# A change to a kernel

A Trainium2 kernel in Tile for eight cores. Each change is traced through the code before it is run; then its result is given, and at the end why.

## The inputs

From the reference program:

~~~python
D_MODEL = 2048
BATCH = 1
SEQ = 256
DEPTH = 1
CHUNK = 64
N_META = 16
ATT_HEADS = 16
ATT_HEAD_DIM = 128
ATT_WIDTH = ATT_HEADS * ATT_HEAD_DIM
CONV_WIDTH = D_MODEL
CONV_GROUPS = 16
CONV_K = 3
Q_BLOCK = 128
EPS = 1e-6
_IN_SIZES = (ATT_WIDTH, ATT_WIDTH, ATT_WIDTH, ATT_HEADS, ATT_WIDTH,
             CONV_WIDTH, CONV_WIDTH, CONV_WIDTH, CONV_WIDTH, D_MODEL, D_MODEL)
N_IN = 4 * ATT_WIDTH + ATT_HEADS + 4 * CONV_WIDTH + 2 * D_MODEL
kernel_name = "fox_shortconv_gated_hybrid_block"
_drawn_inputs = setup_float32
def setup_float32(seed: int = 0) -> dict:
    key = jax.random.key(0)
    ks = jax.random.split(key, 11)
    f32 = jnp.float32
    x = jax.random.normal(ks[0], (BATCH, SEQ, D_MODEL), f32)
    meta_tokens = jax.random.normal(ks[1], (N_META, D_MODEL), f32)
    norm_gain = 1.0 + 0.01 * jax.random.normal(ks[2], (DEPTH, D_MODEL), f32)
    w_in = jax.random.normal(ks[3], (DEPTH, D_MODEL, N_IN), f32) * D_MODEL ** -0.5
    b_f = (jnp.linspace(1.0, 6.0, ATT_HEADS, dtype=f32)[None, :]
           + 0.1 * jax.random.normal(ks[4], (DEPTH, ATT_HEADS), f32))
    conv_w = jax.random.normal(ks[5], (DEPTH, CONV_K, CONV_WIDTH), f32) * CONV_K ** -0.5
    w_att_o = jax.random.normal(ks[6], (DEPTH, ATT_WIDTH, D_MODEL), f32) * ATT_WIDTH ** -0.5
    w_conv_o = jax.random.normal(ks[7], (DEPTH, CONV_WIDTH, D_MODEL), f32) * CONV_WIDTH ** -0.5
    w_out = jax.random.normal(ks[8], (DEPTH, D_MODEL, D_MODEL), f32) * D_MODEL ** -0.5
    final_gain = 1.0 + 0.01 * jax.random.normal(ks[9], (D_MODEL,), f32)
    return {"x": x, "meta_tokens": meta_tokens, "norm_gain": norm_gain, "w_in": w_in,
            "b_f": b_f, "conv_w": conv_w, "w_att_o": w_att_o, "w_conv_o": w_conv_o,
            "w_out": w_out, "final_gain": final_gain}
def setup_float32(seed=0):
    import zlib
    import numpy as np
    out = dict(_drawn_inputs(seed))
    spreads = {}
    factors = {}
    for name, (base, spread) in spreads.items():
        noise = np.random.default_rng([zlib.crc32(name.encode()), seed]).standard_normal(out[name].shape)
        drawn = base * np.exp(spread * noise) if base else spread * noise
        out[name] = __import__('jax').numpy.asarray(drawn.astype(out[name].dtype))
    for name, factor in factors.items():
        out[name] = (out[name] * factor).astype(out[name].dtype)
    return out
def setup_inputs():
    return {k: jnp.asarray(v).astype(jnp.bfloat16) for k, v in setup_float32(0).items()}
~~~

## The kernel

This version passes the check below.

~~~python
import concourse.bass as bass
from concourse import mybir
from concourse.masks import make_causal_mask, make_identity, make_upper_triangular
AF = mybir.ActivationFunctionType
ALU = mybir.AluOpType
BF = mybir.dt.bfloat16
F32 = mybir.dt.float32
AX = mybir.AxisListType
D = 2048
KB = 16
NM = 16
L = 256
T = NM + L
EPS = 1e-6
OFF = dict(q=0, k=2048, v=4096, f=6144, z=6160, u=8208, gb=10256, gc=12304, zc=14352, ma=16400, mc=18448)
def input_shard_spec():
    r8 = ("core_a", "core_b", "hbm")
    return {
        "b_f": (None, r8),
        "conv_w": (None, None, r8),
        "w_att_o": (None, None, r8),
        "w_conv_o": (None, None, r8),
        "w_out": (None, None, r8),
        "final_gain": (r8,),
    }
def kernel(tc, ins, outs):
    nc = tc.nc
    ALL = [list(range(8))]
    out = outs[0]
    pid = nc.sync.partition_id()
    with (
        tc.sbuf_pool(name="const", bufs=1) as cp,
        tc.sbuf_pool(name="wts", bufs=1) as wp,
        tc.sbuf_pool(name="act", bufs=1) as ap_,
        tc.sbuf_pool(name="tmp", bufs=2) as tp,
        tc.psum_pool(name="psp", bufs=4) as psp,
        tc.psum_pool(name="psa", bufs=2) as psa,
        tc.psum_pool(name="pst", bufs=2) as pst,
    ):
        x = ins["x"]
        xr = ap_.tile([128, 2, D], BF, name="xr")
        mr = ap_.tile([NM, D], BF, name="mr")
        gc_rows = cp.tile([22, 128], BF, name="gc_rows")
        nc.scalar.dma_start(out=gc_rows[0:16, :], in_=ins["norm_gain"][0].rearrange("(a b) -> a b", b=128))
        nc.scalar.dma_start(out=gc_rows[16:22, :], in_=ins["conv_w"][0].rearrange("j (a b) -> (j a) b", b=128))
        for c in range(4):
            s = bass.ts(c, 512)
            nc.scalar.dma_start(out=xr[:, :, s], in_=x[0, :, s].rearrange("(t p) d -> p t d", p=128))
            if c == 0:
                nc.scalar.dma_start(out=mr[:], in_=ins["meta_tokens"][:, :])
        bfb = cp.tile([128, 2], BF, name="bfb")
        fgb = cp.tile([128, 256], BF, name="fgb")
        nc.gpsimd.dma_start(out=bfb[:], in_=ins["b_f"][0:1, :].to_broadcast([128, 2]))
        nc.gpsimd.dma_start(out=fgb[:], in_=ins["final_gain"][:].unsqueeze(0).to_broadcast([128, 256]))
        W = {}
        win = ins["w_in"][0].rearrange("(k p) n -> p k n", p=128)
        def load_w(key, n=256):
            ts_ = []
            for h in range(2):
                t = wp.tile([128, 8, n], BF, name=f"w_{key}{h}")
                step = 256 if n == 256 else 2
                nc.sync.dma_start(out=t[:], in_=win[:, 8 * h : 8 * h + 8, bass.ds(pid * step + OFF[key], n)])
                ts_.append(t)
            W[key] = ts_
        def load_o(key, src):
            ts_ = []
            v = src[0].rearrange("(k p) n -> p k n", p=128)
            for h in range(2):
                t = wp.tile([128, 8, 256], BF, name=f"w_{key}{h}")
                nc.sync.dma_start(out=t[:], in_=v[:, 8 * h : 8 * h + 8, :])
                ts_.append(t)
            W[key] = ts_
        load_w("v")
        with nc.allow_non_contiguous_dma(reason="two forget columns"):
            load_w("f", 2)
        for key in ("q", "k", "z", "u", "gc", "gb", "zc", "ma", "mc"):
            load_w(key)
        load_o("ao", ins["w_att_o"])
        load_o("co", ins["w_conv_o"])
        load_o("wo", ins["w_out"])
        xres = ap_.tile([128, 2, 256], BF, name="xres")
        nc.sync.dma_start(out=xres[:], in_=x[0, :, bass.ds(pid * 256, 256)].rearrange("(t p) d -> p t d", p=128))
        def wk(key, kb):
            return W[key][kb // 8][:, kb % 8, :]
        ident = cp.tile([128, 128], BF, name="ident")
        make_identity(nc, ident[:])
        maskneg = cp.tile([128, 128], BF, name="maskneg")
        make_causal_mask(nc, maskneg[:], mask_val=-1e30)
        tri = cp.tile([128, 256], BF, name="tri")
        nc.vector.memset(tri[:, 128:256], 1.0)
        make_upper_triangular(nc, tri[:, 0:128], val=1.0, diag=True)
        trim = cp.tile([NM, T], BF, name="trim")
        nc.vector.memset(trim[:, NM:T], 1.0)
        make_upper_triangular(nc, trim[:, 0:NM], val=1.0, diag=True)
        onesf = cp.tile([128, 128], F32, name="onesf")
        nc.vector.memset(onesf[:], 1.0)
        identf = cp.tile([128, 128], F32, name="identf")
        nc.vector.tensor_copy(out=identf[:], in_=ident[:])
        mhalf = cp.tile([128, 1], F32, name="mhalf")
        nc.vector.memset(mhalf[:], -0.5)
        gps = pst.tile([128, 22], BF, name="tr")
        nc.tensor.transpose(gps[:], gc_rows[:], ident[0:22, 0:22])
        gcv = cp.tile([128, 22], F32, name="gcv")
        nc.vector.tensor_copy(out=gcv[:], in_=gps[:])
        hT = ap_.tile([128, KB, T], BF, name="hT")
        for kb in range(KB):
            ps = psp.tile([128, T], BF, name="proj")
            c = bass.ts(kb, 128)
            nc.tensor.transpose(ps[:, NM : NM + 128], xr[:, 0, c], ident[:])
            nc.tensor.transpose(ps[:, NM + 128 : T], xr[:, 1, c], ident[:])
            nc.tensor.transpose(ps[:, 0:NM], mr[:, c], ident[0:NM, 0:NM])
            if kb % 3 == 2:
                nc.scalar.activation(hT[:, kb, :], ps[:], AF.Copy, scale=gcv[:, kb : kb + 1])
            else:
                nc.vector.tensor_scalar(out=hT[:, kb, :], in0=ps[:], scalar1=gcv[:, kb : kb + 1], scalar2=None, op0=ALU.mult)
        rows = [(mr[:], NM), (xr[:, 0, :], 128), (xr[:, 1, :], 128)]
        TOK = [(0, NM), (NM, 128), (NM + 128, 128)]
        rs = []
        junk_t = cp.tile([128, D], BF, name="sqj")
        bps = psa.tile([128, T], F32, name="att")
        for i, (src, n) in enumerate(rows):
            junk = junk_t[0:n, :]
            ss = cp.tile([n, 1], F32, name=f"ss{i}")
            nc.scalar.activation(junk, src, AF.Square, accum_out=ss[:])
            ms = cp.tile([n, 1], F32, name=f"ms{i}")
            nc.vector.tensor_scalar(out=ms[:], in0=ss[:], scalar1=1.0 / D, scalar2=EPS, op0=ALU.mult, op1=ALU.add)
            r = cp.tile([n, 1], F32, name=f"rs{i}")
            nc.gpsimd.tensor_tensor(out=r[:], in0=ms[:], in1=mhalf[0:n, :], op=ALU.pow)
            rs.append(r)
            dg = cp.tile([n, n], F32, name=f"dg{i}")
            nc.vector.tensor_scalar(out=dg[:], in0=identf[0:n, 0:n], scalar1=r[:], scalar2=None, op0=ALU.mult)
            o_, n_ = TOK[i]
            nc.tensor.matmul(bps[:, o_ : o_ + n_], lhsT=onesf[0:n, :], rhs=dg[:], start=True, stop=True)
        rsb = cp.tile([128, T], F32, name="rsb")
        nc.vector.tensor_copy(out=rsb[:], in_=bps[:])
        rsb2 = cp.tile([128, T], F32, name="rsb2")
        nc.vector.tensor_tensor(out=rsb2[:], in0=rsb[:], in1=rsb[:], op=ALU.mult)
        vs = []
        nlf = []
        for i, (o_, n) in enumerate(TOK):
            ps = psp.tile([n, 258], F32, name="proj")
            for kb in range(KB):
                nc.tensor.matmul(ps[:, 0:256], lhsT=hT[:, kb, o_ : o_ + n], rhs=wk("v", kb), start=(kb == 0), stop=False, skip_group_check=True)
                nc.tensor.matmul(ps[:, 256:258], lhsT=hT[:, kb, o_ : o_ + n], rhs=wk("f", kb), start=False, stop=(kb == KB - 1), skip_group_check=True)
            v = ap_.tile([n, 256], BF, name=f"v{i}")
            nc.scalar.activation(v[:], ps[:, 0:256], AF.Copy, scale=rs[i][:])
            vs.append(v)
            fl = cp.tile([n, 2], F32, name=f"fl{i}")
            nc.vector.scalar_tensor_tensor(out=fl[:], in0=ps[:, 256:258], scalar=rs[i][:], in1=bfb[0:n, :], op0=ALU.mult, op1=ALU.add)
            ab = cp.tile([n, 2], F32, name=f"ab{i}")
            nc.scalar.activation(ab[:], fl[:], AF.Abs)
            ex = cp.tile([n, 2], F32, name=f"ex{i}")
            nc.scalar.activation(ex[:], ab[:], AF.Exp, scale=-1.0)
            lnv = cp.tile([n, 2], F32, name=f"lnv{i}")
            nc.scalar.activation(lnv[:], ex[:], AF.Ln, bias=1.0)
            mx = cp.tile([n, 2], F32, name=f"mx{i}")
            nc.vector.tensor_scalar(out=mx[:], in0=fl[:], scalar1=-1.0, scalar2=0.0, op0=ALU.mult, op1=ALU.max)
            nl = cp.tile([n, 2], F32, name=f"nl{i}")
            nc.vector.tensor_tensor(out=nl[:], in0=mx[:], in1=lnv[:], op=ALU.add)
            hi = cp.tile([n, 2], BF, name=f"hi{i}")
            nc.vector.tensor_copy(out=hi[:], in_=nl[:])
            lo = cp.tile([n, 2], BF, name=f"lo{i}")
            nc.vector.tensor_tensor(out=lo[:], in0=nl[:], in1=hi[:], op=ALU.subtract)
            hib = cp.tile([n, 2, 128], BF, name=f"hib{i}")
            nc.vector.tensor_copy(out=hib[:], in_=hi[:].unsqueeze(2).to_broadcast([n, 2, 128]))
            lob = cp.tile([n, 2, 128], BF, name=f"lob{i}")
            nc.vector.tensor_copy(out=lob[:], in_=lo[:].unsqueeze(2).to_broadcast([n, 2, 128]))
            nlf.append((hib, lob))
        def proj(key, j, lo, n):
            ps = psp.tile([128, n], F32, name="proj")
            for kb in range(KB):
                nc.tensor.matmul(ps[:], lhsT=wk(key, kb)[:, bass.ts(j, 128)], rhs=hT[:, kb, lo : lo + n], start=(kb == 0), stop=(kb == KB - 1))
            return ps
        qT = ap_.tile([128, 2, L], BF, name="qT")
        kT = ap_.tile([128, 2, T], BF, name="kT")
        for j in range(2):
            ps = proj("q", j, NM, L)
            nc.vector.scalar_tensor_tensor(out=qT[:, j, :], in0=ps[:], scalar=128.0 ** -0.5, in1=rsb[:, NM:T], op0=ALU.mult, op1=ALU.mult)
        for j in range(2):
            ps = proj("k", j, 0, T)
            nc.vector.tensor_tensor(out=kT[:, j, :], in0=ps[:], in1=rsb[:], op=ALU.mult)
        probs = {}
        for h in range(2):
            for qt in range(2):
                kn = NM + 128 * (qt + 1)
                s = psa.tile([128, T], F32, name="att")
                nc.tensor.matmul(s[:, 0:kn], lhsT=qT[:, h, bass.ts(qt, 128)], rhs=kT[:, h, 0:kn], start=True, stop=False, skip_group_check=True)
                for part in range(2):
                    nc.tensor.matmul(s[:, 0:kn], lhsT=nlf[0][part][:, h, :], rhs=trim[:, 0:kn], start=False, stop=False, skip_group_check=True)
                    nc.tensor.matmul(s[:, NM:kn], lhsT=nlf[1][part][:, h, :], rhs=tri[:, 0 : kn - NM], start=False, stop=False, skip_group_check=True)
                    if qt == 1:
                        nc.tensor.matmul(s[:, NM + 128 : kn], lhsT=nlf[2][part][:, h, :], rhs=tri[:, 0:128], start=False, stop=False, skip_group_check=True)
                nc.tensor.matmul(s[:, kn - 128 : kn], lhsT=ident[:], rhs=maskneg[:], start=False, stop=True, skip_group_check=True)
                nm = tp.tile([128, 1], F32, name="nm")
                nc.vector.tensor_reduce(out=nm[:], in_=s[:, 0:kn], op=ALU.max, axis=AX.X, negate=True)
                p = tp.tile([128, T], BF, name="p")
                sm = tp.tile([128, 1], F32, name="sm")
                nc.scalar.activation(p[:, 0:kn], s[:, 0:kn], AF.Exp, bias=nm[:], accum_out=sm[:])
                ri = tp.tile([128, 1], F32, name="ri")
                nc.vector.reciprocal(out=ri[:], in_=sm[:])
                pn = ap_.tile([128, T], BF, name=f"pn{h}{qt}")
                nc.vector.tensor_scalar(out=pn[:, 0:kn], in0=p[:, 0:kn], scalar1=ri[:], scalar2=None, op0=ALU.mult)
                probs[h, qt] = pn
        oT = ap_.tile([128, 2, L], BF, name="oT")
        for h in range(2):
            for qt in range(2):
                pn = probs[h, qt]
                nk = qt + 2
                tps = pst.tile([128, 3, 128], BF, name="tr")
                for i in range(nk):
                    o_, n = TOK[i]
                    nc.tensor.transpose(tps[0:n, i, :], pn[:, o_ : o_ + n], ident[:])
                pT = tp.tile([128, 3, 128], BF, name="pT")
                nc.vector.tensor_copy(out=pT[0:NM, 0, :], in_=tps[0:NM, 0, :])
                nc.vector.tensor_copy(out=pT[:, 1:nk, :], in_=tps[:, 1:nk, :])
                ops = psa.tile([128, 128], F32, name="att")
                for i in range(nk):
                    o_, n = TOK[i]
                    nc.tensor.matmul(ops[:], lhsT=vs[i][:, bass.ts(h, 128)], rhs=pT[0:n, i, :], start=(i == 0), stop=(i == nk - 1))
                nc.scalar.activation(oT[:, h, bass.ts(qt, 128)], ops[:], AF.Copy)
        a_mine = ap_.tile([128, 2, L], BF, name="a_mine")
        c_mine = ap_.tile([128, 2, L], BF, name="c_mine")
        a_all = ap_.tile([128, 8, 2, L], BF, name="a_all")
        c_all = ap_.tile([128, 8, 2, L], BF, name="c_all")
        m_mine = [ap_.tile([128, 2, 128], BF, name=f"m_mine{t}") for t in range(2)]
        m_all = [ap_.tile([128, 8, 2, 128], BF, name=f"m_all{t}") for t in range(2)]
        o_mine = [ap_.tile([128, 258], BF, name=f"o_mine{t}") for t in range(2)]
        o_all = [ap_.tile([128, 8, 258], BF, name=f"o_all{t}") for t in range(2)]
        with tc.collective(
            replica_groups=ALL,
            shared_outs=[a_all[:], c_all[:]] + [t[:] for t in m_all] + [t[:] for t in o_all],
            sems=6,
        ) as cc:
            def gather(slot, every, mine, pat):
                inc = cc.remote_dma_broadcast_einops(every, mine, remote_sem=cc.sems[slot], repeat=pat)
                cc.wait_inc(cc.sems[slot], inc, acquire=[every])
            def silu_gate(ps, o_):
                zs = tp.tile([128, L], F32, name="zs", tag="f32t", bufs=10)
                nc.vector.tensor_tensor(out=zs[:], in0=ps[:], in1=rsb[:, NM:T], op=ALU.mult)
                sg = tp.tile([128, L], F32, name="sg", tag="f32t", bufs=10)
                nc.scalar.activation(sg[:], zs[:], AF.Sigmoid)
                gz = tp.tile([128, L], F32, name="gz", tag="f32t", bufs=10)
                nc.vector.tensor_tensor(out=gz[:], in0=zs[:], in1=sg[:], op=ALU.mult)
                nc.vector.tensor_tensor(out=o_[0], in0=o_[1], in1=gz[:], op=ALU.mult)
            for j in range(2):
                ps = proj("z", j, NM, L)
                silu_gate(ps, (a_mine[:, j, :], oT[:, j, :]))
            gather(0, a_all[:], a_mine[:], "R p j t -> S p R j t")
            for j in range(2):
                pu = proj("u", j, NM - 2, L + 2)
                pg = proj("gc", j, NM - 2, L + 2)
                t1 = tp.tile([128, L + 2], F32, name="t1", tag="f32t", bufs=10)
                nc.vector.tensor_tensor(out=t1[:], in0=pu[:], in1=rsb2[:, NM - 2 : T], op=ALU.mult)
                cu = tp.tile([128, L + 2], F32, name="cu", tag="f32t", bufs=10)
                nc.vector.tensor_tensor(out=cu[:], in0=pg[:], in1=t1[:], op=ALU.mult)
                cw = [gcv[:, 16 + 2 * i + j : 17 + 2 * i + j] for i in range(3)]
                acc = tp.tile([128, L], F32, name="acc", tag="f32t", bufs=10)
                nc.vector.tensor_scalar(out=acc[:], in0=cu[:, 0:L], scalar1=cw[0], scalar2=None, op0=ALU.mult)
                acc2 = tp.tile([128, L], F32, name="acc2", tag="f32t", bufs=10)
                nc.vector.scalar_tensor_tensor(out=acc2[:], in0=cu[:, 1 : L + 1], scalar=cw[1], in1=acc[:], op0=ALU.mult, op1=ALU.add)
                acc3 = tp.tile([128, L], F32, name="acc3", tag="f32t", bufs=10)
                nc.vector.scalar_tensor_tensor(out=acc3[:], in0=cu[:, 2 : L + 2], scalar=cw[2], in1=acc2[:], op0=ALU.mult, op1=ALU.add)
                acc4 = tp.tile([128, L], F32, name="acc4", tag="f32t", bufs=10)
                nc.vector.tensor_tensor(out=acc4[:], in0=acc3[:], in1=rsb[:, NM:T], op=ALU.mult)
                pb = proj("gb", j, NM, L)
                acc5 = tp.tile([128, L], F32, name="acc5", tag="f32t", bufs=10)
                nc.vector.tensor_tensor(out=acc5[:], in0=pb[:], in1=acc4[:], op=ALU.mult)
                pz = proj("zc", j, NM, L)
                silu_gate(pz, (c_mine[:, j, :], acc5[:]))
            gather(1, c_all[:], c_mine[:], "R p j t -> S p R j t")
            sgm = {}
            for key in ("ma", "mc"):
                for j in range(2):
                    ps = proj(key, j, NM, L)
                    zs = tp.tile([128, L], F32, name="zs", tag="f32t", bufs=10)
                    nc.vector.tensor_tensor(out=zs[:], in0=ps[:], in1=rsb[:, NM:T], op=ALU.mult)
                    sg = ap_.tile([128, L], F32, name=f"sg_{key}{j}")
                    nc.scalar.activation(sg[:], zs[:], AF.Sigmoid)
                    sgm[key, j] = sg
            def branch(key, every, j, t):
                ps = psp.tile([128, 128], F32, name="proj")
                for kb in range(KB):
                    nc.tensor.matmul(ps[:], lhsT=wk(key, kb)[:, bass.ts(j, 128)], rhs=every[:, kb // 2, kb % 2, bass.ts(t, 128)], start=(kb == 0), stop=(kb == KB - 1))
                return ps
            for t in range(2):
                ts_ = bass.ts(t, 128)
                yas = []
                for j in range(2):
                    ya = branch("ao", a_all, j, t)
                    y1 = tp.tile([128, 128], F32, name="y1")
                    nc.vector.tensor_tensor(out=y1[:], in0=ya[:], in1=sgm["ma", j][:, ts_], op=ALU.mult)
                    yas.append(y1)
                for j in range(2):
                    yc = branch("co", c_all, j, t)
                    y2 = tp.tile([128, 128], F32, name="y2")
                    nc.vector.tensor_tensor(out=y2[:], in0=yc[:], in1=sgm["mc", j][:, ts_], op=ALU.mult)
                    nc.vector.tensor_tensor(out=m_mine[t][:, j, :], in0=yas[j][:], in1=y2[:], op=ALU.add)
                gather(2 + t, m_all[t][:], m_mine[t][:], "R p j t -> S p R j t")
            for t in range(2):
                ps = psp.tile([128, 256], F32, name="proj")
                for kb in range(KB):
                    nc.tensor.matmul(ps[:], lhsT=m_all[t][:, kb // 2, kb % 2, :], rhs=wk("wo", kb), start=(kb == 0), stop=(kb == KB - 1))
                r = tp.tile([128, 256], F32, name="r", tag="f32t", bufs=10)
                nc.vector.tensor_tensor(out=r[:], in0=ps[:], in1=xres[:, t, :], op=ALU.add)
                junk = tp.tile([128, 256], F32, name="rj", tag="f32t", bufs=10)
                sso = tp.tile([128, 1], F32, name="sso")
                nc.scalar.activation(junk[:], r[:], AF.Square, accum_out=sso[:])
                nc.vector.tensor_copy(out=o_mine[t][:, 256:257], in_=sso[:])
                nc.vector.tensor_tensor(out=o_mine[t][:, 257:258], in0=sso[:], in1=o_mine[t][:, 256:257], op=ALU.subtract)
                nc.vector.tensor_tensor(out=o_mine[t][:, 0:256], in0=r[:], in1=fgb[:], op=ALU.mult)
                gather(4 + t, o_all[t][:], o_mine[t][:], "R p c -> S p R c")
            fo_all = ap_.tile([128, 2, D], BF, name="fo_all", tag="xr")
            for t in range(2):
                st = tp.tile([128, 1], F32, name="st")
                nc.vector.tensor_reduce(out=st[:], in_=o_all[t][:, :, 256:258], op=ALU.add, axis=AX.XY)
                ms = tp.tile([128, 1], F32, name="fms")
                nc.vector.tensor_scalar(out=ms[:], in0=st[:], scalar1=1.0 / D, scalar2=EPS, op0=ALU.mult, op1=ALU.add)
                rf = tp.tile([128, 1], F32, name="rf")
                nc.gpsimd.tensor_tensor(out=rf[:], in0=ms[:], in1=mhalf[:], op=ALU.pow)
                fo = fo_all[:, t, :].rearrange("p (a b) -> p a b", a=8)
                nc.vector.tensor_scalar(out=fo[:, 0:5, :], in0=o_all[t][:, 0:5, 0:256], scalar1=rf[:], scalar2=None, op0=ALU.mult)
                nc.scalar.activation(fo[:, 5:8, :], o_all[t][:, 5:8, 0:256], AF.Copy, scale=rf[:])
                nc.sync.dma_start(out=out[0, bass.ts(t, 128), :], in_=fo_all[:, t, :])
~~~

## The check

Each version is built for the chip and then run in the instruction-level simulator with its race detector on. The run must end, and the outputs must be finite and agree with the reference within bounds. A version can fail by a data race, a semaphore race, a deadlock, NaN or inf, wrong values, a read of memory that it has not written, or a refusal by the build. The simulator fills memory that was never written with NaN and refuses most reads of bytes that still belong to an earlier tile. Tile gives a tile its slot at its first write; tiles of one tag take their slots in the order in which the code first writes them, while other ready work may be reordered; a deadlock over slots is found when the kernel is built. The race detector takes semaphore waits and drains, with what follows from them, as order. Queue order serves between TensorE's matmuls and transposes, except in the row-tile case below; on another engine it does not order a compute instruction's write after an earlier compute instruction's read, whatever the distance. It also counts as data races, when nothing orders them, two engines on one PSUM bank and 32-partition quadrant, reads included; two matmuls from different row tiles of one tiling mode into one bank and quadrant; and two Pool instructions in which different Q7 cores both read or both write the same 16 partitions, the cores being counted from each operand's start partition. A wait on an engine's compute instruction covers its earlier compute instructions. Most reads of SBUF or PSUM bytes last written under another tensor's name are refused, padding included.

## Change 1, to the kernel above

~~~diff
--- before.py
+++ after.py
@@ -1,6 +1,6 @@
 import concourse.bass as bass
 from concourse import mybir
-from concourse.masks import make_causal_mask, make_identity, make_upper_triangular
+from concourse.masks import make_causal_mask, make_identity
 AF = mybir.ActivationFunctionType
 ALU = mybir.AluOpType
 BF = mybir.dt.bfloat16
@@ -33,6 +33,7 @@
         tc.sbuf_pool(name="wts", bufs=1) as wp,
         tc.sbuf_pool(name="act", bufs=1) as ap_,
         tc.sbuf_pool(name="tmp", bufs=2) as tp,
+        tc.tile_pool(name="dram", bufs=1, space=bass.MemoryType.DRAM) as dp,
         tc.psum_pool(name="psp", bufs=4) as psp,
         tc.psum_pool(name="psa", bufs=2) as psa,
         tc.psum_pool(name="pst", bufs=2) as pst,
@@ -40,111 +41,139 @@
         x = ins["x"]
         xr = ap_.tile([128, 2, D], BF, name="xr")
         mr = ap_.tile([NM, D], BF, name="mr")
-        gc_rows = cp.tile([22, 128], BF, name="gc_rows")
-        nc.scalar.dma_start(out=gc_rows[0:16, :], in_=ins["norm_gain"][0].rearrange("(a b) -> a b", b=128))
-        nc.scalar.dma_start(out=gc_rows[16:22, :], in_=ins["conv_w"][0].rearrange("j (a b) -> (j a) b", b=128))
+        gc_rows = cp.tile([16, 128], BF, name="gc_rows")
+        nc.gpsimd.dma_start(out=gc_rows[:], in_=ins["norm_gain"][0].rearrange("(a b) -> a b", b=128))
         for c in range(4):
             s = bass.ts(c, 512)
             nc.scalar.dma_start(out=xr[:, :, s], in_=x[0, :, s].rearrange("(t p) d -> p t d", p=128))
             if c == 0:
                 nc.scalar.dma_start(out=mr[:], in_=ins["meta_tokens"][:, :])
+        nc.scalar.preload_act_table_set("natural_log_exp_and_others")
         bfb = cp.tile([128, 2], BF, name="bfb")
         fgb = cp.tile([128, 256], BF, name="fgb")
         nc.gpsimd.dma_start(out=bfb[:], in_=ins["b_f"][0:1, :].to_broadcast([128, 2]))
         nc.gpsimd.dma_start(out=fgb[:], in_=ins["final_gain"][:].unsqueeze(0).to_broadcast([128, 256]))
         W = {}
         win = ins["w_in"][0].rearrange("(k p) n -> p k n", p=128)
-        def load_w(key, n=256):
-            ts_ = []
-            for h in range(2):
-                t = wp.tile([128, 8, n], BF, name=f"w_{key}{h}")
-                step = 256 if n == 256 else 2
-                nc.sync.dma_start(out=t[:], in_=win[:, 8 * h : 8 * h + 8, bass.ds(pid * step + OFF[key], n)])
-                ts_.append(t)
-            W[key] = ts_
+        issued = []
+        def wdma(out_, in_):
+            d = nc.sync.dma_start(out=out_, in_=in_)
+            if len(issued) >= 3:
+                tc.add_manual_dep(d.ins, issued[-3].ins.name, mybir.DependencyInfo(mybir.DependencyClass.Sync, mybir.DependencyReason.DATA), reason="weight stream depth")
+            issued.append(d)
+        def wtile(key, h):
+            if key not in W:
+                n = 258 if key == "v" else 256
+                W[key] = [wp.tile([128, 8, n], BF, name=f"w_{key}{i}") for i in range(2)]
+            return W[key][h]
+        def load_w(key, h):
+            t = wtile(key, h)
+            wdma(t[:, :, 0:256], win[:, 8 * h : 8 * h + 8, bass.ds(pid * 256 + OFF[key], 256)])
+            if key == "v":
+                with nc.allow_non_contiguous_dma(reason="two forget columns"):
+                    wdma(t[:, :, 256:258], win[:, 8 * h : 8 * h + 8, bass.ds(pid * 2 + OFF["f"], 2)])
         def load_o(key, src):
-            ts_ = []
             v = src[0].rearrange("(k p) n -> p k n", p=128)
             for h in range(2):
-                t = wp.tile([128, 8, 256], BF, name=f"w_{key}{h}")
-                nc.sync.dma_start(out=t[:], in_=v[:, 8 * h : 8 * h + 8, :])
-                ts_.append(t)
-            W[key] = ts_
-        load_w("v")
-        with nc.allow_non_contiguous_dma(reason="two forget columns"):
-            load_w("f", 2)
-        for key in ("q", "k", "z", "u", "gc", "gb", "zc", "ma", "mc"):
-            load_w(key)
+                wdma(wtile(key, h)[:], v[:, 8 * h : 8 * h + 8, :])
+        for h in range(2):
+            for key in ("q", "k"):
+                load_w(key, h)
+        for key in ("v", "z", "u", "gc", "gb", "zc", "ma", "mc"):
+            for h in range(2):
+                load_w(key, h)
         load_o("ao", ins["w_att_o"])
         load_o("co", ins["w_conv_o"])
         load_o("wo", ins["w_out"])
-        xres = ap_.tile([128, 2, 256], BF, name="xres")
-        nc.sync.dma_start(out=xres[:], in_=x[0, :, bass.ds(pid * 256, 256)].rearrange("(t p) d -> p t d", p=128))
+        xres = ap_.tile([128, 2, 256], BF, name="xres", tag="warm")
+        wdma(xres[:], x[0, :, bass.ds(pid * 256, 256)].rearrange("(t p) d -> p t d", p=128))
         def wk(key, kb):
             return W[key][kb // 8][:, kb % 8, :]
+        warm = ap_.tile([128, 512], BF, name="warm", tag="warm")
+        nc.vector.memset(warm[:], 0.0)
+        wps = psa.tile([128, 512], F32, name="att")
+        for i in range(9):
+            nc.tensor.matmul(wps[:], lhsT=warm[:, 0:128], rhs=warm[:], start=True, stop=True)
         ident = cp.tile([128, 128], BF, name="ident")
         make_identity(nc, ident[:])
-        maskneg = cp.tile([128, 128], BF, name="maskneg")
-        make_causal_mask(nc, maskneg[:], mask_val=-1e30)
-        tri = cp.tile([128, 256], BF, name="tri")
-        nc.vector.memset(tri[:, 128:256], 1.0)
-        make_upper_triangular(nc, tri[:, 0:128], val=1.0, diag=True)
-        trim = cp.tile([NM, T], BF, name="trim")
-        nc.vector.memset(trim[:, NM:T], 1.0)
-        make_upper_triangular(nc, trim[:, 0:NM], val=1.0, diag=True)
-        onesf = cp.tile([128, 128], F32, name="onesf")
-        nc.vector.memset(onesf[:], 1.0)
+        mm = cp.tile([128, T], BF, name="mm")
+        nc.vector.memset(mm[:, 0 : T - 128], 0.0)
+        make_causal_mask(nc, mm[:, T - 128 : T], mask_val=-1e30)
+        ones1 = cp.tile([128, T], F32, name="ones1")
+        nc.vector.memset(ones1[:], 1.0)
+        mhalf = cp.tile([128, 1], F32, name="mhalf")
+        nc.vector.memset(mhalf[:], -0.5)
         identf = cp.tile([128, 128], F32, name="identf")
         nc.vector.tensor_copy(out=identf[:], in_=ident[:])
-        mhalf = cp.tile([128, 1], F32, name="mhalf")
-        nc.vector.memset(mhalf[:], -0.5)
-        gps = pst.tile([128, 22], BF, name="tr")
-        nc.tensor.transpose(gps[:], gc_rows[:], ident[0:22, 0:22])
-        gcv = cp.tile([128, 22], F32, name="gcv")
-        nc.vector.tensor_copy(out=gcv[:], in_=gps[:])
+        gps = pst.tile([128, 16], BF, name="tr")
+        nc.tensor.transpose(gps[:], gc_rows[:], ident[0:16, 0:16])
+        gv = cp.tile([128, 16], F32, name="gv")
+        nc.vector.tensor_copy(out=gv[:], in_=gps[:])
         hT = ap_.tile([128, KB, T], BF, name="hT")
-        for kb in range(KB):
-            ps = psp.tile([128, T], BF, name="proj")
-            c = bass.ts(kb, 128)
-            nc.tensor.transpose(ps[:, NM : NM + 128], xr[:, 0, c], ident[:])
-            nc.tensor.transpose(ps[:, NM + 128 : T], xr[:, 1, c], ident[:])
-            nc.tensor.transpose(ps[:, 0:NM], mr[:, c], ident[0:NM, 0:NM])
-            if kb % 3 == 2:
-                nc.scalar.activation(hT[:, kb, :], ps[:], AF.Copy, scale=gcv[:, kb : kb + 1])
+        for kp in range(KB // 2):
+            ps = psp.tile([128, 2, T], BF, name="proj")
+            for e in range(2):
+                c = bass.ts(2 * kp + e, 128)
+                nc.tensor.transpose(ps[:, e, NM : NM + 128], xr[:, 0, c], ident[:])
+                nc.tensor.transpose(ps[:, e, NM + 128 : T], xr[:, 1, c], ident[:])
+                nc.tensor.transpose(ps[:, e, 0:NM], mr[:, c], ident[0:NM, 0:NM])
+            if kp % 8 in (1, 3, 6):
+                for e in range(2):
+                    kb = 2 * kp + e
+                    nc.scalar.activation(hT[:, kb, :], ps[:, e, :], AF.Copy, scale=gv[:, kb : kb + 1])
             else:
-                nc.vector.tensor_scalar(out=hT[:, kb, :], in0=ps[:], scalar1=gcv[:, kb : kb + 1], scalar2=None, op0=ALU.mult)
-        rows = [(mr[:], NM), (xr[:, 0, :], 128), (xr[:, 1, :], 128)]
+                nc.vector.tensor_tensor(out=hT[:, 2 * kp : 2 * kp + 2, :], in0=ps[:], in1=gv[:, 2 * kp : 2 * kp + 2].unsqueeze(2).to_broadcast([128, 2, T]), op=ALU.mult)
+        def proj(key, j, lo, n, split=None):
+            ps = psp.tile([128, n], F32, name="proj")
+            for kb in range(KB):
+                nc.tensor.matmul(ps[:], lhsT=wk(key, kb)[:, bass.ts(j, 128)], rhs=hT[:, kb, lo : lo + n], start=(kb == 0), stop=(kb == KB - 1))
+            return ps
+        qk = [("q", 0, NM, L), ("q", 1, NM, L), ("k", 0, 0, T), ("k", 1, 0, T)]
+        qkp = [psp.tile([128, n], F32, name="proj") for (_, _, _, n) in qk]
+        for h in range(2):
+            for (key, j, lo, n), ps in zip(qk, qkp):
+                for kb in range(8 * h, 8 * h + 8):
+                    nc.tensor.matmul(ps[:], lhsT=wk(key, kb)[:, bass.ts(j, 128)], rhs=hT[:, kb, lo : lo + n], start=(kb == 0), stop=(kb == KB - 1))
+        rows = [(xr[:, 0, :], 128), (xr[:, 1, :], 128), (mr[:], NM)]
         TOK = [(0, NM), (NM, 128), (NM + 128, 128)]
-        rs = []
-        junk_t = cp.tile([128, D], BF, name="sqj")
+        rs = {}
         bps = psa.tile([128, T], F32, name="att")
-        for i, (src, n) in enumerate(rows):
-            junk = junk_t[0:n, :]
+        junk_t = [cp.tile([128, D], BF, name="sqjA"), cp.tile([128, D], BF, name="sqjB")]
+        for (src, n), i in zip(rows, (1, 2, 0)):
             ss = cp.tile([n, 1], F32, name=f"ss{i}")
-            nc.scalar.activation(junk, src, AF.Square, accum_out=ss[:])
+            if i == 2:
+                nc.vector.scalar_tensor_tensor(out=junk_t[1][0:n, :], in0=src, scalar=1.0, in1=src, op0=ALU.mult, op1=ALU.mult, accum_out=ss[:])
+            else:
+                nc.scalar.activation(junk_t[0][0:n, :], src, AF.Square, accum_out=ss[:])
             ms = cp.tile([n, 1], F32, name=f"ms{i}")
             nc.vector.tensor_scalar(out=ms[:], in0=ss[:], scalar1=1.0 / D, scalar2=EPS, op0=ALU.mult, op1=ALU.add)
             r = cp.tile([n, 1], F32, name=f"rs{i}")
             nc.gpsimd.tensor_tensor(out=r[:], in0=ms[:], in1=mhalf[0:n, :], op=ALU.pow)
-            rs.append(r)
+            rs[i] = r
             dg = cp.tile([n, n], F32, name=f"dg{i}")
             nc.vector.tensor_scalar(out=dg[:], in0=identf[0:n, 0:n], scalar1=r[:], scalar2=None, op0=ALU.mult)
             o_, n_ = TOK[i]
-            nc.tensor.matmul(bps[:, o_ : o_ + n_], lhsT=onesf[0:n, :], rhs=dg[:], start=True, stop=True)
+            nc.tensor.matmul(bps[:, o_ : o_ + n_], lhsT=ones1[0:n, 0:128], rhs=dg[:], start=True, stop=True)
         rsb = cp.tile([128, T], F32, name="rsb")
         nc.vector.tensor_copy(out=rsb[:], in_=bps[:])
         rsb2 = cp.tile([128, T], F32, name="rsb2")
         nc.vector.tensor_tensor(out=rsb2[:], in0=rsb[:], in1=rsb[:], op=ALU.mult)
-        vs = []
-        nlf = []
-        for i, (o_, n) in enumerate(TOK):
+        qT = ap_.tile([128, 2, L], BF, name="qT")
+        kT = ap_.tile([128, 2, T], BF, name="kT")
+        for j in range(2):
+            nc.vector.scalar_tensor_tensor(out=qT[:, j, :], in0=qkp[j][:], scalar=128.0 ** -0.5, in1=rsb[:, NM:T], op0=ALU.mult, op1=ALU.mult)
+        for j in range(2):
+            nc.vector.tensor_tensor(out=kT[:, j, :], in0=qkp[2 + j][:], in1=rsb[:], op=ALU.mult)
+        vs = {}
+        scr = dp.tile([2, T], F32, name="scr")
+        for i in (1, 2, 0):
+            o_, n = TOK[i]
             ps = psp.tile([n, 258], F32, name="proj")
             for kb in range(KB):
-                nc.tensor.matmul(ps[:, 0:256], lhsT=hT[:, kb, o_ : o_ + n], rhs=wk("v", kb), start=(kb == 0), stop=False, skip_group_check=True)
-                nc.tensor.matmul(ps[:, 256:258], lhsT=hT[:, kb, o_ : o_ + n], rhs=wk("f", kb), start=False, stop=(kb == KB - 1), skip_group_check=True)
+                nc.tensor.matmul(ps[:], lhsT=hT[:, kb, o_ : o_ + n], rhs=wk("v", kb), start=(kb == 0), stop=(kb == KB - 1))
             v = ap_.tile([n, 256], BF, name=f"v{i}")
             nc.scalar.activation(v[:], ps[:, 0:256], AF.Copy, scale=rs[i][:])
-            vs.append(v)
+            vs[i] = v
             fl = cp.tile([n, 2], F32, name=f"fl{i}")
             nc.vector.scalar_tensor_tensor(out=fl[:], in0=ps[:, 256:258], scalar=rs[i][:], in1=bfb[0:n, :], op0=ALU.mult, op1=ALU.add)
             ab = cp.tile([n, 2], F32, name=f"ab{i}")
@@ -157,45 +186,33 @@
             nc.vector.tensor_scalar(out=mx[:], in0=fl[:], scalar1=-1.0, scalar2=0.0, op0=ALU.mult, op1=ALU.max)
             nl = cp.tile([n, 2], F32, name=f"nl{i}")
             nc.vector.tensor_tensor(out=nl[:], in0=mx[:], in1=lnv[:], op=ALU.add)
-            hi = cp.tile([n, 2], BF, name=f"hi{i}")
-            nc.vector.tensor_copy(out=hi[:], in_=nl[:])
-            lo = cp.tile([n, 2], BF, name=f"lo{i}")
-            nc.vector.tensor_tensor(out=lo[:], in0=nl[:], in1=hi[:], op=ALU.subtract)
-            hib = cp.tile([n, 2, 128], BF, name=f"hib{i}")
-            nc.vector.tensor_copy(out=hib[:], in_=hi[:].unsqueeze(2).to_broadcast([n, 2, 128]))
-            lob = cp.tile([n, 2, 128], BF, name=f"lob{i}")
-            nc.vector.tensor_copy(out=lob[:], in_=lo[:].unsqueeze(2).to_broadcast([n, 2, 128]))
-            nlf.append((hib, lob))
-        def proj(key, j, lo, n):
-            ps = psp.tile([128, n], F32, name="proj")
-            for kb in range(KB):
-                nc.tensor.matmul(ps[:], lhsT=wk(key, kb)[:, bass.ts(j, 128)], rhs=hT[:, kb, lo : lo + n], start=(kb == 0), stop=(kb == KB - 1))
-            return ps
-        qT = ap_.tile([128, 2, L], BF, name="qT")
-        kT = ap_.tile([128, 2, T], BF, name="kT")
-        for j in range(2):
-            ps = proj("q", j, NM, L)
-            nc.vector.scalar_tensor_tensor(out=qT[:, j, :], in0=ps[:], scalar=128.0 ** -0.5, in1=rsb[:, NM:T], op0=ALU.mult, op1=ALU.mult)
-        for j in range(2):
-            ps = proj("k", j, 0, T)
-            nc.vector.tensor_tensor(out=kT[:, j, :], in0=ps[:], in1=rsb[:], op=ALU.mult)
+            with nc.allow_non_contiguous_dma(reason="forget gates to rows"):
+                nc.gpsimd.dma_start(out=scr[:, o_ : o_ + n].rearrange("h t -> t h"), in_=nl[:])
+        z_ps = [proj("z", j, NM, L) for j in range(2)]
+        nlb = cp.tile([128, 2, T], F32, name="nlb")
+        nc.gpsimd.dma_start(out=nlb[:], in_=scr[:].rearrange("h t -> (h t)").unsqueeze(0).to_broadcast([128, 2 * T]).rearrange("p (h t) -> p h t", h=2))
+        cum = cp.tile([128, 2, T], F32, name="cum")
+        bias = {}
+        for h in range(2):
+            nc.vector.tensor_tensor_scan(out=cum[:, h, :], data0=ones1[:], data1=nlb[:, h, :], initial=0.0, op0=ALU.mult, op1=ALU.add)
+            for qt in range(2):
+                kn = NM + 128 * (qt + 1)
+                b = cp.tile([128, kn], F32, name=f"bias{h}{qt}")
+                nc.gpsimd.tensor_tensor(out=b[:], in0=cum[:, h, 0:kn], in1=mm[:, T - kn : T], op=ALU.add)
+                bias[h, qt] = b
         probs = {}
         for h in range(2):
             for qt in range(2):
                 kn = NM + 128 * (qt + 1)
                 s = psa.tile([128, T], F32, name="att")
-                nc.tensor.matmul(s[:, 0:kn], lhsT=qT[:, h, bass.ts(qt, 128)], rhs=kT[:, h, 0:kn], start=True, stop=False, skip_group_check=True)
-                for part in range(2):
-                    nc.tensor.matmul(s[:, 0:kn], lhsT=nlf[0][part][:, h, :], rhs=trim[:, 0:kn], start=False, stop=False, skip_group_check=True)
-                    nc.tensor.matmul(s[:, NM:kn], lhsT=nlf[1][part][:, h, :], rhs=tri[:, 0 : kn - NM], start=False, stop=False, skip_group_check=True)
-                    if qt == 1:
-                        nc.tensor.matmul(s[:, NM + 128 : kn], lhsT=nlf[2][part][:, h, :], rhs=tri[:, 0:128], start=False, stop=False, skip_group_check=True)
-                nc.tensor.matmul(s[:, kn - 128 : kn], lhsT=ident[:], rhs=maskneg[:], start=False, stop=True, skip_group_check=True)
+                nc.tensor.matmul(s[:, 0:kn], lhsT=qT[:, h, bass.ts(qt, 128)], rhs=kT[:, h, 0:kn], start=True, stop=True)
+                sb = tp.tile([128, T], F32, name="sb")
+                nc.vector.tensor_tensor(out=sb[:, 0:kn], in0=s[:, 0:kn], in1=bias[h, qt][:], op=ALU.add)
                 nm = tp.tile([128, 1], F32, name="nm")
-                nc.vector.tensor_reduce(out=nm[:], in_=s[:, 0:kn], op=ALU.max, axis=AX.X, negate=True)
+                nc.vector.tensor_reduce(out=nm[:], in_=sb[:, 0:kn], op=ALU.max, axis=AX.X, negate=True)
                 p = tp.tile([128, T], BF, name="p")
                 sm = tp.tile([128, 1], F32, name="sm")
-                nc.scalar.activation(p[:, 0:kn], s[:, 0:kn], AF.Exp, bias=nm[:], accum_out=sm[:])
+                nc.scalar.activation(p[:, 0:kn], sb[:, 0:kn], AF.Exp, bias=nm[:], accum_out=sm[:])
                 ri = tp.tile([128, 1], F32, name="ri")
                 nc.vector.reciprocal(out=ri[:], in_=sm[:])
                 pn = ap_.tile([128, T], BF, name=f"pn{h}{qt}")
@@ -218,6 +235,12 @@
                     o_, n = TOK[i]
                     nc.tensor.matmul(ops[:], lhsT=vs[i][:, bass.ts(h, 128)], rhs=pT[0:n, i, :], start=(i == 0), stop=(i == nk - 1))
                 nc.scalar.activation(oT[:, h, bass.ts(qt, 128)], ops[:], AF.Copy)
+        cps = pst.tile([128, 6], BF, name="tr")
+        cw_rows = cp.tile([6, 128], BF, name="cw_rows")
+        nc.gpsimd.dma_start(out=cw_rows[:], in_=ins["conv_w"][0].rearrange("j (a b) -> (j a) b", b=128))
+        nc.tensor.transpose(cps[:], cw_rows[:], ident[0:6, 0:6])
+        cwv = cp.tile([128, 6], F32, name="cwv")
+        nc.vector.tensor_copy(out=cwv[:], in_=cps[:])
         a_mine = ap_.tile([128, 2, L], BF, name="a_mine")
         c_mine = ap_.tile([128, 2, L], BF, name="c_mine")
         a_all = ap_.tile([128, 8, 2, L], BF, name="a_all")
@@ -235,47 +258,47 @@
                 inc = cc.remote_dma_broadcast_einops(every, mine, remote_sem=cc.sems[slot], repeat=pat)
                 cc.wait_inc(cc.sems[slot], inc, acquire=[every])
             def silu_gate(ps, o_):
-                zs = tp.tile([128, L], F32, name="zs", tag="f32t", bufs=10)
+                zs = tp.tile([128, L], F32, name="zs", tag="f32t", bufs=8)
                 nc.vector.tensor_tensor(out=zs[:], in0=ps[:], in1=rsb[:, NM:T], op=ALU.mult)
-                sg = tp.tile([128, L], F32, name="sg", tag="f32t", bufs=10)
+                sg = tp.tile([128, L], F32, name="sg", tag="f32t", bufs=8)
                 nc.scalar.activation(sg[:], zs[:], AF.Sigmoid)
-                gz = tp.tile([128, L], F32, name="gz", tag="f32t", bufs=10)
+                gz = tp.tile([128, L], F32, name="gz", tag="f32t", bufs=8)
                 nc.vector.tensor_tensor(out=gz[:], in0=zs[:], in1=sg[:], op=ALU.mult)
                 nc.vector.tensor_tensor(out=o_[0], in0=o_[1], in1=gz[:], op=ALU.mult)
             for j in range(2):
-                ps = proj("z", j, NM, L)
-                silu_gate(ps, (a_mine[:, j, :], oT[:, j, :]))
+                silu_gate(z_ps[j], (a_mine[:, j, :], oT[:, j, :]))
             gather(0, a_all[:], a_mine[:], "R p j t -> S p R j t")
             for j in range(2):
                 pu = proj("u", j, NM - 2, L + 2)
                 pg = proj("gc", j, NM - 2, L + 2)
-                t1 = tp.tile([128, L + 2], F32, name="t1", tag="f32t", bufs=10)
+                t1 = tp.tile([128, L + 2], F32, name="t1", tag="f32t", bufs=8)
                 nc.vector.tensor_tensor(out=t1[:], in0=pu[:], in1=rsb2[:, NM - 2 : T], op=ALU.mult)
-                cu = tp.tile([128, L + 2], F32, name="cu", tag="f32t", bufs=10)
+                cu = tp.tile([128, L + 2], F32, name="cu", tag="f32t", bufs=8)
                 nc.vector.tensor_tensor(out=cu[:], in0=pg[:], in1=t1[:], op=ALU.mult)
-                cw = [gcv[:, 16 + 2 * i + j : 17 + 2 * i + j] for i in range(3)]
-                acc = tp.tile([128, L], F32, name="acc", tag="f32t", bufs=10)
+                cw = [cwv[:, 2 * i + j : 2 * i + j + 1] for i in range(3)]
+                acc = tp.tile([128, L], F32, name="acc", tag="f32t", bufs=8)
                 nc.vector.tensor_scalar(out=acc[:], in0=cu[:, 0:L], scalar1=cw[0], scalar2=None, op0=ALU.mult)
-                acc2 = tp.tile([128, L], F32, name="acc2", tag="f32t", bufs=10)
+                acc2 = tp.tile([128, L], F32, name="acc2", tag="f32t", bufs=8)
                 nc.vector.scalar_tensor_tensor(out=acc2[:], in0=cu[:, 1 : L + 1], scalar=cw[1], in1=acc[:], op0=ALU.mult, op1=ALU.add)
-                acc3 = tp.tile([128, L], F32, name="acc3", tag="f32t", bufs=10)
+                acc3 = tp.tile([128, L], F32, name="acc3", tag="f32t", bufs=8)
                 nc.vector.scalar_tensor_tensor(out=acc3[:], in0=cu[:, 2 : L + 2], scalar=cw[2], in1=acc2[:], op0=ALU.mult, op1=ALU.add)
-                acc4 = tp.tile([128, L], F32, name="acc4", tag="f32t", bufs=10)
+                acc4 = tp.tile([128, L], F32, name="acc4", tag="f32t", bufs=8)
                 nc.vector.tensor_tensor(out=acc4[:], in0=acc3[:], in1=rsb[:, NM:T], op=ALU.mult)
                 pb = proj("gb", j, NM, L)
-                acc5 = tp.tile([128, L], F32, name="acc5", tag="f32t", bufs=10)
+                acc5 = tp.tile([128, L], F32, name="acc5", tag="f32t", bufs=8)
                 nc.vector.tensor_tensor(out=acc5[:], in0=pb[:], in1=acc4[:], op=ALU.mult)
                 pz = proj("zc", j, NM, L)
                 silu_gate(pz, (c_mine[:, j, :], acc5[:]))
             gather(1, c_all[:], c_mine[:], "R p j t -> S p R j t")
             sgm = {}
+            sg_all = cp.tile([128, 4, L], F32, name="sg_all", tag="sqjA")
             for key in ("ma", "mc"):
                 for j in range(2):
                     ps = proj(key, j, NM, L)
-                    zs = tp.tile([128, L], F32, name="zs", tag="f32t", bufs=10)
+                    zs = tp.tile([128, L], F32, name="zs", tag="f32t", bufs=8)
                     nc.vector.tensor_tensor(out=zs[:], in0=ps[:], in1=rsb[:, NM:T], op=ALU.mult)
-                    sg = ap_.tile([128, L], F32, name=f"sg_{key}{j}")
-                    nc.scalar.activation(sg[:], zs[:], AF.Sigmoid)
+                    sg = sg_all[:, 2 * (key == "mc") + j, :]
+                    nc.scalar.activation(sg, zs[:], AF.Sigmoid)
                     sgm[key, j] = sg
             def branch(key, every, j, t):
                 ps = psp.tile([128, 128], F32, name="proj")
@@ -300,9 +323,9 @@
                 ps = psp.tile([128, 256], F32, name="proj")
                 for kb in range(KB):
                     nc.tensor.matmul(ps[:], lhsT=m_all[t][:, kb // 2, kb % 2, :], rhs=wk("wo", kb), start=(kb == 0), stop=(kb == KB - 1))
-                r = tp.tile([128, 256], F32, name="r", tag="f32t", bufs=10)
+                r = tp.tile([128, 256], F32, name="r", tag="f32t", bufs=8)
                 nc.vector.tensor_tensor(out=r[:], in0=ps[:], in1=xres[:, t, :], op=ALU.add)
-                junk = tp.tile([128, 256], F32, name="rj", tag="f32t", bufs=10)
+                junk = tp.tile([128, 256], F32, name="rj", tag="f32t", bufs=8)
                 sso = tp.tile([128, 1], F32, name="sso")
                 nc.scalar.activation(junk[:], r[:], AF.Square, accum_out=sso[:])
                 nc.vector.tensor_copy(out=o_mine[t][:, 256:257], in_=sso[:])
~~~

### Trace

1. The diff, hunk by hunk.
 - Import: `make_upper_triangular` dropped, and its users with it.
 - Pools: a DRAM pool `dp` added.
 - Loads: `gc_rows` shrinks to 16 rows and moves to gpsimd; an activation table preload is added.
 - Weights: `wdma` chains each load to the third previous one; `w_v` becomes 258 columns and takes in the forget columns; q and k load first.
 - `xres` gets `tag="warm"`. A new tile `warm` has the same tag in `ap_` (bufs=1). Nine matmuls write `wps`, tag `att`.
 - Constants: `mm`, `ones1`; `tri`, `trim`, `maskneg`, `onesf` removed.
 - hT: two blocks per PSUM tile, eight trips.
 - q/k accumulate in four open `proj` tiles, in two halves.
 - Norm statistics: order 1, 2, 0; `rs` becomes a dict; tile 2 squares on VectorE.
 - Forget gates: written to DRAM `scr`, broadcast back into `nlb`, scanned into `cum`, masked into `bias`.
 - Scores: the bias is added on VectorE into `sb`.
 - Conv taps: own tile `cwv`. `f32t` goes from 10 to 8 slots. `sg_all` shares tag `sqjA`.

2. Weight chain. With `issued` of length 3 or more, load i waits for load i-3. Trips: load 3 (k, h=1) waits for load 0 (q, h=0); the last, `xres`, waits for the third load before it, `co` h=1. All edges point backwards, so there is no cycle inside the chain. `wdma(t[:, :, 256:258], ...)` fills the two extra columns, so `wk("v", kb)` is 258 wide and fully written.

3. The `warm` tag. Which tile takes the one slot first? In code order:
 `xres = ap_.tile([128, 2, 256], BF, name="xres", tag="warm")`
 `wdma(xres[:], ...)`
 and only afterwards
 `warm = ap_.tile([128, 512], BF, name="warm", tag="warm")`
 `nc.vector.memset(warm[:], 0.0)`.
 Both are 1024 bytes per partition and `ap_` has bufs=1. Tiles of one tag are first written in the order the code writes them, so `xres` holds the slot first and `warm` must wait for its release.

4. When is `xres` released? Its readers are `nc.vector.tensor_tensor(out=r[:], in0=ps[:], in1=xres[:, t, :], op=ALU.add)` for t=0 and t=1, near the kernel's end. The memset of `warm` therefore waits for the t=1 add.

5. Does that add need anything behind `warm`? `wps = psa.tile([128, 512], F32, name="att")` is first written by `nc.tensor.matmul(wps[:], lhsT=warm[:, 0:128], ...)`, which needs the memset. The next `att` tile is `bps`. The tag has two slots, so space alone would let `bps` in; but first writes of one tag follow code order, and `wps` comes first. So the first matmul into `bps` waits behind the warm matmuls.

6. From `bps` forward: `rsb` is copied from `bps`; `qT`, `kT` and all sigmoids multiply by `rsb`; `sgm` feeds `m_mine`; `gather(2 + t, ...)` fills `m_all[t]`; the `wo` matmuls read `m_all[t]`, and `r` reads their result together with `xres`. The cycle: memset `warm` waits for the release of `xres`; that waits for the `r` adds; those wait for `m_all`, for `rsb`, for `bps`, for `wps`, for `warm`. No line breaks it.

7. Could other ready work be reordered to escape? Reordering among ready work does not swap two tiles of one tag. The DMA into `xres` has only backward dependencies, but even a late DMA keeps its place ahead of `warm`. The cycle is independent of timing.

8. SBUF space, in bytes per partition with 32-byte padding. Weights: 24 × 4096 + 2 × 4128 = 106560. `ap_`: 65856, with `fo_all` in `xr`'s slot and `xres`/`warm` in one. `tmp`: 8 × 1056 for `f32t`, 1088 `p`, 2176 `sb`, 1536 `pT`, 2048 `y1` and `y2`, 448 small, 15744 in all. `const`: 3296 early tiles, 8192 squares, 1088 `dg`, 2176 `rsb` and `rsb2`, 864 small, 4352 `nlb` and `cum`, 3328 `bias`, 288 conv, 23584 in all. Total 211744 against 224 KiB less 16 KiB, about 212,800. It fits by about 1,100; any space the collective takes is not printed.

9. PSUM. `psp` 4, `psa` 2, `pst` 2 make eight banks. `wps` fills one bank: 512 × 4 = 2048 bytes. The transposes' tile is 2 × 272 × 2 = 1088 bytes. Four q/k tiles use all four `proj` slots while open, after the hT tiles drain; each is its own bank, so the interleaved groups do not clear each other's bits. They are freed by `qT`/`kT`, which need `rsb` from `psa`, a different tag. The v tiles then `z_ps` follow in order; z holds two slots until `silu_gate`, and `pu`/`pg` take the other two. No second cycle.

10. Operands. `nc.gpsimd.tensor_tensor(out=b[:], in0=cum..., in1=mm...)` is SBUF only, which respects the Trainium skill's PSUM page: GpSimd cannot touch PSUM. VectorE reads `s` as its only PSUM input. `mm[:, T - kn : T]` has its last 128 columns as the causal mask: kn=144 gives 16 zeros then the mask, kn=272 the whole tile.

11. `scr`. Rows 16:144, 144:272 and 0:16 are written for both heads before the broadcast, so all 544 values exist; Tile tracks the DRAM tile. The scan gives the running sum over 272 keys, equal to the removed triangular matmuls.

12. `sg_all` under `sqjA`: 4 × 256 × 4 = 4096 bytes, as `junk_t[0]`. The first writer in code is the square, whose tile has no later use, so this sharing runs the right way round, unlike `warm`.

13. Weighing. The remaining places close on the printed lines; the space margin is thin. The tag cycle of steps 3 to 6 is certain on every schedule and would be met while the build allocates slots. Forecast: a deadlock over slots found at the build.

Verdict before the run: it deadlocks (chance of passing: 5 in 100).

### Result

The version deadlocked.

~~~text
concourse.bass_interp.DeadlockException: Deadlock detected!
Tile proj_399 (needed by I-400, InstMatmult from kernel.py::173) is waiting for a slot of tag 'proj' (without tag= or offset=, a tile's tag is its name) of pool 'psp' (bufs=4); all of that tag's slots are held by proj_290, proj_291, proj_292, proj_293.
Tile warm_189 (needed by I-190, InstMemset from kernel.py::93) is waiting for a slot of tag 'warm' (without tag= or offset=, a tile's tag is its name) of pool 'act' (bufs=1); all of that tag's slots are held by xres_187.
If the tiles on a line above must be live at the same time, raise bufs= for their tag or give some of them another tag.
Core 0, ins I-192, InstMatmult from kernel.py::96 deadlocked waiting for instruction I-190, InstMemset from kernel.py::93 to complete in instruction I-192
Core 0, ins I-193, InstMatmult from kernel.py::96 deadlocked waiting for instruction I-190, InstMemset from kernel.py::93 to complete in instruction I-193
Core 0, ins I-193, InstMatmult from kernel.py::96 deadlocked waiting for instruction I-192, InstMatmult from kernel.py::96 to start in instruction I-193
Core 0, ins I-194, InstMatmult from kernel.py::96 deadlocked waiting for instruction I-193, InstMatmult from kernel.py::96 to start in instruction I-194
Core 0, ins I-197, InstMatmult from kernel.py::96 deadlocked waiting for instruction I-190, InstMemset from kernels/tile_own_796314f7d1f
~~~

## Why change 1 failed

Another version passed the same check. Against the failing version:

~~~diff
--- before.py
+++ after.py
@@ -85,11 +85,11 @@
         load_o("ao", ins["w_att_o"])
         load_o("co", ins["w_conv_o"])
         load_o("wo", ins["w_out"])
-        xres = ap_.tile([128, 2, 256], BF, name="xres", tag="warm")
+        xres = ap_.tile([128, 2, 256], BF, name="xres")
         wdma(xres[:], x[0, :, bass.ds(pid * 256, 256)].rearrange("(t p) d -> p t d", p=128))
         def wk(key, kb):
             return W[key][kb // 8][:, kb % 8, :]
-        warm = ap_.tile([128, 512], BF, name="warm", tag="warm")
+        warm = cp.tile([128, 512], BF, name="warm", tag="sqjB")
         nc.vector.memset(warm[:], 0.0)
         wps = psa.tile([128, 512], F32, name="att")
         for i in range(9):
~~~

The rule is the settled one that tiles of one tag are first written in code order and hold a slot until released; the message confirms it with `warm_189` waiting on `xres_187`, tag `warm`, pool `act`, bufs=1.

In code, `wdma(xres[:], ...)` precedes `nc.vector.memset(warm[:], 0.0)`, so `xres` takes the only slot. Its last readers are the adds `in1=xres[:, t, :]` near the end. These need the `wo` matmuls, which read `m_all`; through `acquire=[every]` those reads wait for the count that the cores' sends from `m_mine` raise, and `m_mine` needs `rsb`, copied from `bps`. `bps` shares tag `att` with `wps`, whose matmuls come earlier in code and read `warm`. So the memset (I-190) waits for the adds, and the adds wait for the memset; I-192 to I-194 queue behind it.

The first line of the message is likely a consequence: `proj_290` to `proj_293` bear four numbers in a row, which fits the `qkp` list, made with no instruction between its tiles; they are freed only by `qT` and `kT`, which need `rsb`.

Both lines of the repair bear on it: `xres` loses the shared tag, and `warm` moves to `cp` with `tag="sqjB"`, where the next user, `junk_t[1]`, is written later and `warm` is released after its nine matmuls. That cures the cycle. Either change alone would also separate the two (not run).

On a chip. The build stops while the instructions are being ordered, so no program exists and nothing reaches a chip.

The trace in hindsight. The forecast was right, and its cause is the message's. Steps 3 to 6 decided it: `xres` first in the slot, `warm` behind it, and the way back through `wps`, `bps` and `rsb`. No step that bears on the verdict is false. Step 11 is loose in two words: the ranges 16:144, 144:272 and 0:16 are columns of the `[2, T]` tile `scr`, not rows, and the scan equals the removed matmuls only up to rounding, since those summed bf16 high and low parts; the 544 values stand. Recounted: weights 106560, `ap_` 65856, `tmp` 15744, `const` 23584, sum 211744, margin about 1,100; the 1024-byte tiles, the chain indices and the mask slice also hold.

The `proj` line does not contradict step 9's "No second cycle", since those slots wait for `rsb`. The pass settles, for this check, the doubts on space, `scr`, `sg_all` and the Pool add; the repair leaves the sum unchanged, as `warm` fits in the 4096-byte `sqjB` slot. Step 8 left the collective's own space open, unprinted.

To carry over. When a change puts two tiles under one tag with bufs=1, check that the tile written first in code is finished before anything its own last reader depends on needs the second tile; a long-lived load written ahead of a start-up tile closes a cycle when the load's last reader depends on work behind that start-up tile.
